# A change to a kernel

A Trainium2 kernel in Tile. Each change is traced through the code before it is run; then its result is given, and at the end why.

## The inputs

From the reference program:

~~~python
D_MODEL = 1024
BATCH = 1
SEQ = 256
DEPTH = 2
DEC_BATCH = 8
DEC_SEQ = 4
PAST_LEN = 2048
PAGE_SIZE = 128
HEAD_DIM = 128
DN_HEADS = 4
DN_DK = HEAD_DIM
DN_DV = HEAD_DIM
DN_QKV = 2 * DN_HEADS * DN_DK + DN_HEADS * DN_DV
CONV_W = 4
RET_HEADS = 4
RET_DK = HEAD_DIM
RET_DV = HEAD_DIM
RET_WIDTH = RET_HEADS * RET_DV
ROPE_BASE = 10000.0
ML_HEADS = 4
ML_DK = HEAD_DIM
ML_DV = HEAD_DIM
ML_WIDTH = ML_HEADS * ML_DV
D_FF = 4 * D_MODEL
CHUNK = 64
DEEPNORM_ALPHA = (2 * DEPTH) ** 0.25
DEEPNORM_BETA = (8 * DEPTH) ** -0.25
LN_EPS = 1e-5
RMS_EPS = 1e-6
PROJ_SIZES = (DN_QKV, DN_HEADS * DN_DV, DN_HEADS, DN_HEADS,
              RET_HEADS * RET_DK, RET_HEADS * RET_DK, RET_WIDTH, RET_WIDTH,
              ML_HEADS * ML_DK, ML_HEADS * ML_DK, ML_WIDTH, ML_WIDTH, ML_HEADS, ML_HEADS,
              3 * D_MODEL)
PROJ_WIDTH = sum(PROJ_SIZES)
kernel_name = 'hybrid_deltanet_retention_mlstm_step'
~~~

The reference program's inputs, by name, type and shape:

~~~text
x_prompt: float32 [1, 256, 1024]
x_sample: float32 [8, 4, 1024]
state_dn_conv: float32 [2, 8, 3, 1536]
state_dn_S: float32 [2, 8, 4, 128, 128]
state_ret_R: float32 [2, 8, 4, 128, 128]
state_ml_C: float32 [2, 8, 4, 128, 128]
state_ml_n: float32 [2, 8, 4, 128]
state_ml_m: float32 [2, 8, 4]
w_in: float32 [2, 1024, 9232]
dn_conv_w: float32 [2, 4, 1536]
dn_A_log: float32 [2, 4]
dn_dt_bias: float32 [2, 4]
dn_norm_w: float32 [2, 128]
ml_i_bias: float32 [2, 4]
ml_f_bias: float32 [2, 4]
ml_norm_w: float32 [2, 512]
w_br_a: float32 [2, 512, 1024]
w_br_b: float32 [2, 512, 1024]
w_br_c: float32 [2, 512, 1024]
w_out: float32 [2, 1024, 1024]
ln1_g: float32 [2, 1024]
ln1_b: float32 [2, 1024]
w_ff1: float32 [2, 1024, 4096]
w_ff2: float32 [2, 4096, 1024]
ln2_g: float32 [2, 1024]
ln2_b: float32 [2, 1024]
~~~

## The kernel

This version passes the check below. Parts that the changes do not touch are left out, as marked.

~~~python
from contextlib import nullcontext
import numpy as np
import concourse.bass as bass
import concourse.tile as tile
from concourse import mybir
from concourse._compat import with_exitstack
F32 = mybir.dt.float32
F32R = mybir.dt.float32r
BF16 = mybir.dt.bfloat16
I32 = mybir.dt.int32
AF = mybir.ActivationFunctionType
ALU = mybir.AluOpType
AX = mybir.AxisListType
PSUM = bass.MemoryType.PSUM
DRAM = bass.MemoryType.DRAM
AHEAD_IN = (0, 0, 0, 0, 1, 2, 3, 4, 5)
AHEAD_FF = (0, 0, 0, 0, 0, 0, 0, 0, 5)
GROUP = 3
FILL_C = (3, 3, 2, 3)
FILL_T = (12, 8, 8)
FILL_M = (4, 4, 4)
FILL_Q = (72, 8, 8, 2)
FILL_X = (8, 11, 10, 9, 8, 8, 10, 10, 9)
P = 128
D = 1024
T = 288
TP = 256
NB = 8
NS = 4
H = 4
L = 2
DFF = 4096
ALPHA = (2 * L) ** 0.25
LN_EPS = 1e-5
RMS_EPS = 1e-6
PAST = 2048
BIG = 1e30
SEG = {}
# ... lines 39 to 44 left out
CVW = 315
SB0 = 259
CONST = {}
_W = 0
for _n, _s in (("rm", T), ("mrst", T), ("sgn", 1), ("dsel", 64), ("kdec", 9), ("qdec", 1), ("stk", 10), ("ohbh", 32),
               ("gsel", 44),
               ("cos", T), ("sin", T), ("rdiag", 512), ("roff", 512), ("rsam", 128), ("ohr", 256), ("m32", 128),
               ("m128", 128), ("cm16", 128)):
    CONST[_n] = (_W, _s)
    _W += _s
CONST_W = _W
def host_consts():
    c = np.zeros((P, CONST_W), np.float32)
    def put(n, a):
        o, s = CONST[n]
        c[:, o:o + s] = a
# ... lines 61 to 63 left out
    pos = np.concatenate([np.arange(TP), np.tile(PAST + np.arange(NS), NB)]).astype(np.float32)
# ... lines 65 to 74 left out
    for h in range(H):
        rd[:, h] = np.where(t >= s, np.exp((t - s) * lg[h] * (t >= s)), 0.0) * ks
        ro[:, h] = np.exp((t + P - s) * lg[h]) * ks
    put("rdiag", rd.reshape(P, -1))
    put("roff", ro.reshape(P, -1))
    hh, tok = np.arange(P) // 32, np.arange(P) % 32
    bb, tt = tok // NS, tok % NS
    same = (hh[:, None] == hh[None, :]) & (bb[:, None] == bb[None, :])
    le = same & (tt[:, None] <= tt[None, :])
    put("rsam", np.where(le, np.exp((tt[None, :] - tt[:, None]) * lg[hh][:, None] * le), 0.0) * ks)
    put("ohr", np.broadcast_to((np.arange(NB)[:, None] == (np.arange(32) // NS)[None, :]).reshape(1, -1), (P, 256)))
    put("ohbh", ((bb[:, None] == np.arange(NB)[None, :])[:, :, None]
                 & (hh[:, None] == np.arange(H)[None, :])[:, None, :]).reshape(P, 32))
    put("m32", (s // 32 == t // 32) & (s // 16 > t // 16))
    put("m128", s // 32 > t // 32)
    rm = np.ones((P, T))
    rm[:, 0] = 0
    rm[:, TP::NS] = 0
    rm[64:96, P] = 0
    put("rm", rm)
    mr = np.zeros((P, T))
    mr[:, 0] = -BIG
    mr[:, TP::NS] = -BIG
    put("mrst", mr)
    kd = np.zeros((P, 9))
# ... lines 100 to 117 left out
    stk = np.zeros((P, 10))
# ... lines 119 to 140 left out
    eye16 = np.tile(np.eye(16, dtype=np.float32).reshape(1, 256), (72, 1))
    return c, m.reshape(P, -1), sel, lgam, np.eye(P, dtype=np.float32), eye16
CHUNKS = ("dq", "dk", "dv", "z", "rq", "rk", "rv", "rg", "mq", "mk", "mv", "mo", "g")
# ... lines 144 to 148 left out
VECS = {}
_V = 0
# ... lines 151 to 154 left out
VEC_W = _V
def tiles_of(w, kt, cw):
    l, k, n = w.shape
    w = w.reshape(l, k // (kt * P), kt, P, n // cw, cw)
    return np.ascontiguousarray(w.transpose(0, 1, 4, 3, 2, 5)).reshape(l, k // (kt * P), n // cw, P, kt * cw)
def device_arrays(inp):
# ... lines 161 to 178 left out
        st = i[n].reshape(L, 4, 8, P, P).transpose(0, 1, 3, 2, 4)
# ... lines 180 to 182 left out
    v = np.zeros((L, P, VEC_W), np.float32)
    def put(n, a):
        o, s = VECS[n]
        v[:, :, o:o + s] = a
# ... lines 187 to 203 left out
OUTS = (("y", (P, 8 * T)), ("o_conv", (L, P, 12 * 27)), ("p_S", (L, P, 512)), ("p_R", (L, P, 512)),
        ("p_C", (L, P, 512)), ("o_n", (L, P, 36)), ("o_m", (L, 4, 9)), ("s_S", (L, 4, P, 8 * P)),
        ("s_R", (L, 4, P, 8 * P)), ("s_C", (L, 4, P, 8 * P)))
def results_of(r):
    asc = np.ascontiguousarray
    y = asc(r["y"].reshape(P, 8, T).transpose(2, 1, 0)).reshape(T, D)
    cv = r["o_conv"].reshape(L, P, 12, 27).transpose(0, 3, 2, 1).reshape(L, 27, 1536)
    n = r["o_n"].transpose(0, 2, 1)
    m = r["o_m"]
    ps = [asc(r[k].reshape(L, P, H, P).transpose(0, 2, 1, 3)).reshape(L, 1, H, P, P) for k in ("p_S", "p_R", "p_C")]
    ss = [asc(r[k].reshape(L, 4, P, 8, P).transpose(0, 1, 3, 2, 4)).reshape(L, NB, H, P, P)
          for k in ("s_S", "s_R", "s_C")]
    return (y[:TP].reshape(1, TP, D), y[TP:].reshape(NB, NS, D),
            asc(cv[:, :3]).reshape(L, 1, 3, 1536), *ps, asc(n[:, :4]).reshape(L, 1, H, P),
            asc(m[:, :, 0]).reshape(L, 1, H),
            asc(cv[:, 3:]).reshape(L, NB, 3, 1536), *ss, asc(n[:, 4:]).reshape(L, NB, H, P),
            asc(m[:, :, 1:].transpose(0, 2, 1)))
@with_exitstack
def tile_trunk(ctx, tc, a):
    nc = tc.nc
    GAM4 = host_consts()[3]
    V, S, G, PE, SP = nc.vector, nc.scalar, nc.gpsimd, nc.tensor, nc.sync
    def pool(name, bufs, **k):
        return ctx.enter_context(tc.tile_pool(name=name, bufs=bufs, **k))
    cp = pool("cp", 1)
    wp = pool("wp", 4)
    xp = pool("xp", 1)
    bp = pool("bp", 18)
    rp = pool("rp", 9)
    hp = pool("hp", 7)
    kp = pool("kp", 1)
    pmm = pool("pmm", 3, space=PSUM)
    pmx = pool("pmx", 5, space=PSUM)
    dp = pool("dp", 1, space=DRAM)
    cnt = [0]
    def nm(s):
        cnt[0] += 1
        return f"{s}_{cnt[0]}"
    def B(name, dt=F32):
        return bp.tile([P, 1260], dt, tag="B", name=nm(name))
    def u9(tl):
        return tl[:, :1152].rearrange("p (u s) -> p u s", s=P)
    def h4(tl):
        return tl[:, :1152].rearrange("p (h t) -> p h t", t=T)
    def HT(name, dt=F32):
        return hp.tile([P, 512], dt, tag="H", name=nm(name))
    def R(name, dt=F32):
        return rp.tile([P, T], dt, tag="R", name=nm(name))
    def PX(name):
        return pmx.tile([P, 512], F32, tag="px", name=nm(name))
    def PM(name):
        return pmm.tile([P, 512], F32, tag="pm", name=nm(name))
    def K(name, *shape, dt=F32, bufs=None):
        kw = {} if bufs is None else {"bufs": bufs}
        return kp.tile([P] + list(shape), dt, tag=name, name=nm(name), **kw)
    XF = xp.tile([P, 8, T], F32, tag="XF", name=nm("XF"))
    XH = xp.tile([P, 8, T + 2], F32R, tag="XH", name=nm("XH"))
    XL = xp.tile([P, 8, T + 2], F32R, tag="XL", name=nm("XL"))
    ones = cp.tile([P, P], F32, name="ones")
    V.memset(ones, 1.0 / 128.0)
    RB = cp.tile([P, T], F32R, name="RB")
    V.memset(RB.bitcast(F32), 0.0)
    vec = cp.tile([P, L, VEC_W], F32, name="vec")
    ident = cp.tile([P, P], F32, name="ident")
    cst = cp.tile([P, CONST_W], F32, name="cst")
    msk = cp.tile([P, 7, P], BF16, name="msk")
    selr = cp.tile([P, 8], F32, name="selr")
    sel = cp.tile([P, 8], F32R, name="sel")
    def C(n):
        o, s_ = CONST[n]
        return cst[:, o:o + s_]
    def VEC(l, n_, i, n=1):
        o = VECS[n_][0] + i
        return vec[:, l, o:o + n]
    def split(dst_h, dst_l, src, scale=None):
        if scale is None:
            S.copy(dst_h, src)
            V.tensor_tensor(dst_l, src, dst_h.bitcast(F32), op=ALU.subtract)
        else:
            S.activation(dst_h, src, AF.Copy, scale=scale)
            V.scalar_tensor_tensor(dst_l, src, scale, dst_h.bitcast(F32), op0=ALU.mult, op1=ALU.subtract)
    class Stream:
        def __init__(self, blocks, KT):
            self.blocks, self.KT, self.after = list(blocks), KT, None
            self.ready = []
        def get(self, where="W", parts=1):
            if not self.ready:
                KT = self.KT
                sw = 1024 // KT
                r = wp.tile([P, KT, sw], F32, tag="wr", name=nm("wr"))
# ... lines 294 to 297 left out
                if where == "W":
                    hi = wp.tile([P, KT, sw], F32R, tag="wh", name=nm("wh"), bufs=3)
                    lo = wp.tile([P, KT, sw], F32R, tag="wl", name=nm("wl"), bufs=3)
# ... lines 301 to 308 left out
    def mm3(ps, hi, lo, xh, xl, start=True, stop=True):
        KT = len(xh)
        for k in range(KT):
            PE.matmul(ps, hi[:, k, :], xh[k], start=start and k == 0, stop=False)
            PE.matmul(ps, hi[:, k, :], xl[k], start=False, stop=False)
            PE.matmul(ps, lo[:, k, :], xh[k], start=False, stop=stop and k == KT - 1)
    def mm3_group(pss, tiles, xh, xl, ks=range(8)):
        for k in ks:
            for ps, (hi, lo) in zip(pss, tiles):
                PE.matmul(ps, hi[:, k, :], xh[k], start=k == 0, stop=False)
                PE.matmul(ps, hi[:, k, :], xl[k], start=False, stop=False)
                PE.matmul(ps, lo[:, k, :], xh[k], start=False, stop=k == 7)
    def rsqrt(out, x, shape):
        f = (lambda n_: K(f"{n_}{shape[0]}", *shape))
        y, t_ = f("rsy"), f("rst")
        V.tensor_scalar(y.bitcast(I32), x.bitcast(I32), 1, None, op0=ALU.logical_shift_right)
        V.tensor_scalar(y.bitcast(I32), y.bitcast(I32), -1, 0x5F1FFFF9, op0=ALU.mult, op1=ALU.add)
        V.tensor_tensor(t_, y, y, op=ALU.mult)
        V.tensor_tensor(t_, t_, x, op=ALU.mult)
        V.tensor_scalar(t_, t_, -0.703952253, 0.703952253 * 2.38924456, op0=ALU.mult, op1=ALU.add)
        V.tensor_tensor(y, y, t_, op=ALU.mult)
        V.tensor_tensor(t_, y, y, op=ALU.mult)
        V.tensor_tensor(t_, t_, x, op=ALU.mult)
        u_ = f("rsu")
        V.tensor_scalar(u_, t_, 0.375, -1.25, op0=ALU.mult, op1=ALU.add)
        V.tensor_tensor(u_, u_, t_, op=ALU.mult)
        V.scalar_tensor_tensor(out, u_, 1.875, y, op0=ALU.add, op1=ALU.mult)
    def bc(col, n):
        return col.unsqueeze(2).to_broadcast([col.shape[0], col.shape[1], n])
    def bcm(m, n):
        return m.unsqueeze(1).to_broadcast([P, n, m.shape[1]])
    GRP = ((0, 4), (4, 8), (8, 9))
    def transpose9(src_p, src_s, evac):
        for g, (u0, u1) in enumerate(GRP):
            ps = PX("tp")
            for u in range(u0, u1):
                src = src_p(u // 4, u % 4) if u < 8 else src_s
                PE.transpose(ps[:, (u - u0) * P:(u - u0 + 1) * P], src, ident)
            evac(u0, u1, ps[:, :(u1 - u0) * P].rearrange("p (u s) -> p u s", s=P))
    def sumsq(dst, src9):
        sq = u9(B("sq"))
        S.activation(sq, src9, AF.Square)
        V.tensor_reduce(dst, sq, axis=AX.X, op=ALU.add)
    ps = PX("warm")
    for _ in range(14):
        PE.matmul(ps[:, :T], RB[:, :P], RB, start=True, stop=True)
# ... lines 355 to 360 left out
            tiles0 = [first_st.get("B", 2)]
    def in_stream(l, seg, n):
        return Stream([a["w_in"][l, CH0[seg] + i] for i in range(n)], 8)
    def gate_weights(l):
        gw = R("gw")[:, :TP].rearrange("p (k c) -> p k c", k=8)
        SP.dma_start(gw.rearrange("p k c -> p (k c)"), a["w_gate"][l])
        return gw
    def prefetch_in(l):
        sk, sv = in_stream(l, "dk", 4), in_stream(l, "dv", 4)
        got, gw = [], []
        def at(f):
            if f == 2:
                gw.append(gate_weights(l))
            n = AHEAD_IN[f]
            while len(got) < n:
                got.append((sk if len(got) < 4 else sv).get("B"))
            return got[:GROUP], (got[GROUP:], sv, gw[0] if gw else None)
        return at
    tiles0 += [first_st.get("B", 2), first_st.get("B", 2)]
# ... lines 380 to 382 left out
        ps = PM("pj")
# ... lines 384 to 386 left out
    for l in range(L):
# ... lines 388 to 390 left out
        def tick(n=1):
            while later and n:
                later.pop(0)()
                n -= 1
        def proj(seg, fn, st=None, done=(), n=4):
            st = in_stream(l, seg, n) if st is None else st
            for j in range(n):
                if j < len(done):
                    fn(j, done[j])
                    continue
                hi, lo = st.get()
                ps = PM("pj")
                mm3(ps[:, :T], hi, lo, xh, xl)
                fn(j, ps[:, :T])
                tick()
        class Filler:
            def __init__(self, seg, ev):
                self.st, self.ev, self.j, self.k = in_stream(l, seg, 4), ev, 0, 0
                self.done = self.then = None
# ... lines 410 to 432 left out
        def paced(fill, ms, f):
            if not ms:
                return f()
            with tc.issue_after(pe_last[0].ins):
                ins = fill(0, ms)
            with tc.issue_after(ins.ins) if ins is not None else nullcontext():
                return f()
# ... lines 440 to 452 left out
        def silu_gate(seg, fill=False):
            ZG = h4(B("ZG"))
            def ev(j, ps):
                S.activation(ZG[:, j, :], ps, AF.Tanh, scale=0.5)
                V.scalar_tensor_tensor(ZG[:, j, :], ZG[:, j, :], 1.0, ps, op0=ALU.add, op1=ALU.mult)
            if fill:
                return ZG, Filler(seg, ev)
            proj(seg, ev)
            return ZG
        def tproj(seg, scale=None, fill=False):
            X_ = h4(B(seg))
            def ev(j, ps):
                if scale is None:
                    S.copy(X_[:, j, :], ps)
                else:
                    S.activation(X_[:, j, :], ps, AF.Copy, scale=scale)
            if fill:
                return X_, Filler(seg, ev)
            proj(seg, ev)
            return X_
        def sample_of(X_, name):
            s_ = K(name, H, 32, bufs=1)
            V.tensor_copy(s_, X_[:, :, TP:T])
            return s_.rearrange("p h t -> p (h t)")
        def rotary(X_):
            Y_ = h4(B("rot"))
            SP.dma_start(Y_[0:64], X_[64:128])
            SP.dma_start(Y_[64:128], X_[0:64])
            V.tensor_tensor(X_, X_, bcm(C("cos"), 4), op=ALU.mult)
            G.tensor_tensor(Y_, Y_, bcm(C("sin"), 4), op=ALU.mult)
            V.tensor_tensor(X_, X_, Y_, op=ALU.add)
            return X_
        conv = {}
        cstate = K("cstate", T)
        SP.dma_start(cstate, a["cstate"][l])
        def conv_group(gi, seg, st=None, done=()):
            CV = B("CV")
            cv = CV[:, :4 * CVW].rearrange("p (h w) -> p h w", w=CVW)
            cvs = cv[:, :, SB0:SB0 + 56].rearrange("p h (b w) -> p h b w", w=7)
            G.memset(cv[:, :, 0:3], 0.0)
            G.tensor_copy(cvs[:, :, :, 0:3],
                          cstate[:, 96 * gi:96 * gi + 96].rearrange("p (h b w) -> p h b w", h=4, b=NB))
            def ev(j, ps):
                S.copy(cv[:, j, 3:SB0], ps[:, :TP])
                S.copy(cvs[:, j, :, 3:7], ps[:, TP:T].rearrange("p (b t) -> p b t", t=NS))
            proj(seg, ev, st, done)
            ncv = K("ncv", 4, 27)
            G.tensor_copy(ncv[:, :, 0:3], cv[:, :, SB0 - 3:SB0])
            G.tensor_copy(ncv[:, :, 3:27].rearrange("p h (b w) -> p h b w", w=3), cvs[:, :, :, 4:7])
            G.dma_start(a["o_conv"][l, :, 108 * gi:108 * gi + 108], ncv.rearrange("p h w -> p (h w)"))
            CO = B("CO")
            co = CO[:, :4 * CVW].rearrange("p (h w) -> p h w", w=CVW)
            n = CVW - 3
            G.memset(co[:, :, n:CVW], 0.0)
            for j in range(4):
                S.activation(co[:, j, :n], cv[:, j, 0:n], AF.Copy, scale=VEC(l, "conv", gi * 4 + j))
                for w in range(1, 4):
                    V.scalar_tensor_tensor(co[:, j, :n], cv[:, j, w:w + n], VEC(l, "conv", 12 * w + gi * 4 + j),
                                           co[:, j, :n], op0=ALU.mult, op1=ALU.add)
            S.activation(CV, CO, AF.Tanh, scale=0.5)
            V.scalar_tensor_tensor(CO, CV, 1.0, CO, op0=ALU.add, op1=ALU.mult)
# ... lines 514 to 517 left out
        GT = R("GT")
        ps = PX("gate")
# ... lines 520 to 524 left out
        ps = PX("gate")
# ... lines 526 to 543 left out
        U = R("U")
        V.tensor_scalar(U, GT, C("sgn"), None, op0=ALU.mult)
        E_ = R("E")
        S.activation(E_, U, AF.Abs)
        S.activation(E_, E_, AF.Exp, scale=-1.0)
        den = R("den")
        V.tensor_scalar(den, E_, 2.0, None, op0=ALU.add)
        V.reciprocal(den, den)
        V.tensor_tensor(E_, E_, den, op=ALU.mult)
        s2 = den
        V.tensor_tensor(s2, E_, E_, op=ALU.mult)
# ... lines 555 to 558 left out
        V.scalar_tensor_tensor(pl, pl, 1.0, E_, op0=ALU.add, op1=ALU.mult)
        V.tensor_scalar(U, U, 0.0, None, op0=ALU.max)
        V.scalar_tensor_tensor(U, pl, 2.0, U, op0=ALU.mult, op1=ALU.add)
        V.tensor_scalar(U, U, sc, None, op0=ALU.mult)
        CS = R("CS")
        V.tensor_tensor_scan(CS, C("rm"), U, 0.0, op0=ALU.mult, op1=ALU.add)
        Fr, gc = CS[32:36], CS[64:68]
        IT = R("IT")
# ... lines 567 to 578 left out
        LB = R("LB")
        def s84(ap):
            return ap[:, TP:T].rearrange("p (b t) -> p b t", t=NS)
# ... lines 582 to 603 left out
        rqs = sample_of(rq, "cs0")
# ... lines 605 to 614 left out
        ps = PX("dec")
        PE.matmul(ps[:, :64], ones, dr.rearrange("p i b h -> p (i b h)"), start=True, stop=True)
        fill(FILL_C[1])
        DEC = K("DEC", 2, 32)
        V.tensor_scalar(DEC.rearrange("p i x -> p (i x)"), ps[:, :64], 128.0, None, op0=ALU.mult)
        COL = K("COL", 8, 9)
        ps = PX("colp")
# ... lines 622 to 629 left out
        ps = PX("cols")
# ... lines 631 to 642 left out
        WX = K("WX", 2, H)
        S.activation(WX, ps[:, 2 * P:3 * P].rearrange("p (y x) -> p y x", x=32)[:, 1:3, 0:H], AF.Exp)
        EC = K("EC", 6, 9)
        S.activation(EC, COL[:, 2:8, :], AF.Exp)
        beta, acol, gcol = COL[:, 0, :], COL[:, 1, :], COL[:, 2, :]
        egc, emm, egl, ekw, ews = EC[:, 0, :], EC[:, 1, :], EC[:, 3, :], EC[:, 4, :], EC[:, 5, :]
        cd = K("cd", 3, 9)
        ngc, hb, be = cd[:, 0, :], cd[:, 1, :], cd[:, 2, :]
        V.tensor_scalar(ngc, gcol, -1.0, None, op0=ALU.mult)
        V.tensor_scalar(hb, beta, 0.5, None, op0=ALU.mult)
        V.tensor_tensor(be, beta, egc, op=ALU.mult)
        fill(FILL_T[0])
        ssqk = K("ssqk", 2, 9)
        co, cs_ = conv["dk"]
        KR = u9(B("KR"))
        transpose9(lambda c, h: co[:, h, c * P:(c + 1) * P], cs_, lambda u0, u1, ps: S.copy(KR[:, u0:u1], ps))
        sumsq(ssqk[:, 1], KR)
        rqk = K("rqk", 2, 9)
        V.tensor_scalar(ssqk[:, 1], ssqk[:, 1], 4.0 * RMS_EPS, None, op0=ALU.add)
        rsqrt(rqk[:, 1], ssqk[:, 1], [9])
        bsc = K("bsc", 2, 9)
        hbr, br2 = bsc[:, 0, :], bsc[:, 1, :]
        V.tensor_tensor(hbr, hb, rqk[:, 1], op=ALU.mult)
        V.tensor_tensor(br2, rqk[:, 1], rqk[:, 1], op=ALU.mult)
        V.tensor_tensor(be, be, br2, op=ALU.mult)
        V.tensor_tensor(br2, br2, beta, op=ALU.mult)
        def kt(u):
            return cs_ if u == 8 else co[:, u % 4, (u // 4) * P:(u // 4 + 1) * P]
        fill(FILL_T[1])
        co_v, cs_v = conv["dv"]
# ... lines 673 to 676 left out
        co_q, cs_q = conv["dq"]
        QS = u9(B("QS"))
# ... lines 679 to 684 left out
        def mm4(name, lhs, rhs, u0=0, u1=4):
            ps = PX(name)
            for u in range(u0, u1):
                pe_last[0] = PE.matmul(ps[:, (u - u0) * P:(u - u0 + 1) * P], lhs(u), rhs(u), start=True, stop=True)
            return ps[:, :(u1 - u0) * P].rearrange("p (u s) -> p u s", s=P)
        def rowmask(base, m, c, fresh_mask=True):
            ps = PX("rm")
            if m is not None:
                PE.matmul(ps, msk[:, 0, :], bcm(msk[:, m, :], 4), start=True, stop=False)
            for h in range(H):
                PE.matmul(ps[:, h * P:(h + 1) * P], sel[:, base + h:base + h + 1].to_broadcast([P, P]),
                          RB[:, c * P:(c + 1) * P], start=m is None and h == 0, stop=h == 3)
            return ps.rearrange("p (h t) -> p h t", t=P)
        def rowmask_s(base, m):
            ps = PX("rms")
            PE.matmul(ps[:, :P], msk[:, 0, :], msk[:, m, :], start=True, stop=False)
            for h in range(H):
                PE.matmul(ps[:, 32 * h:32 * h + 32], sel[:, base + h:base + h + 1].to_broadcast([P, P]),
                          RB[:, TP:T], start=False, stop=h == 3)
            return ps[:, :P]
        E2, E1 = u9(B("E2")), u9(B("E1"))
        egl1 = K("egl1", H)
        for c in range(2):
# ... lines 708 to 713 left out
            for h in range(H):
                S.activation(E1[:, 4 * c + h], ps[:, h, :], AF.Exp, bias=gcol[:, 4 * c + h:4 * c + h + 1], scale=-1.0)
            fill(FILL_M[0])
        ps = rowmask_s(0, 4)
        S.activation(E2[:, 8], ps, AF.Exp, bias=ngc[:, 8:9])
        ps = rowmask_s(0, 5)
        S.activation(E1[:, 8], ps, AF.Exp, bias=gcol[:, 8:9], scale=-1.0)
        G.tensor_tensor(E1, E1, bc(br2, P), op=ALU.mult)
        MM = E1
        for u0, u1 in GRP:
            ps = PX("G")
            for u in range(u0, u1):
                PE.matmul(ps[:, (u - u0) * P:(u - u0 + 1) * P], kt(u), kt(u), start=True, stop=True)
            fill(FILL_M[1])
            V.tensor_tensor(MM[:, u0:u1], E1[:, u0:u1], ps[:, :(u1 - u0) * P].rearrange("p (u s) -> p u s", s=P),
                            op=ALU.mult)
        for c in range(2):
            ps = mm4("KQ", lambda u: kt(u), lambda u: co_q[:, u % 4, c * P:(c + 1) * P], 4 * c, 4 * c + 4)
            V.tensor_tensor(E2[:, 4 * c:4 * c + 4], E2[:, 4 * c:4 * c + 4], ps, op=ALU.mult)
        fill(FILL_M[2])
        ps = PX("KQs")
        PE.matmul(ps[:, :P], cs_, cs_q, start=True, stop=True)
        V.tensor_tensor(E2[:, 8], E2[:, 8], ps[:, :P], op=ALU.mult)
        PT = E2
        KP = KR
        G.tensor_tensor(KP, KR, bc(egl, P), op=ALU.mult)
        md = dp.tile([P, 9, P], F32, tag=f"md{l}", name=f"md{l}")
        qd = dp.tile([8, 16, 9, 16], F32, tag=f"qd{l}", name=f"qd{l}")
        SP.dma_start(md, MM)
        MC = R("MC")[:, :256].rearrange("p (i j) -> p i j", j=16)
        XC = R("XC")[:, :256].rearrange("p (i j) -> p i j", j=16)
# ... lines 745 to 747 left out
        TC = R("TC")
        for j in range(15):
            n = 15 - j
            tv = TC[:72, :n * (j + 1)].rearrange("p (i j) -> p i j", j=j + 1)
            V.tensor_tensor(tv, MC[:72, j + 1:16, j:j + 1].to_broadcast([72, n, j + 1]),
                            XC[:72, j:j + 1, 0:j + 1].to_broadcast([72, n, j + 1]), op=ALU.mult)
            V.tensor_tensor(XC[:72, j + 1:16, 0:j + 1], XC[:72, j + 1:16, 0:j + 1], tv, op=ALU.subtract)
        for b in range(8):
            SP.dma_start(qd[b].rearrange("i u j -> u i j"), XC[9 * b:9 * b + 9])
        qc = R("qc")[:, :144].rearrange("p (u j) -> p u j", j=16)
        SP.dma_start(qc, qd.rearrange("b i u j -> (b i) u j"))
        def qmask(qs_ap):
            m_ = B("qm")[:, :1024].rearrange("p (h b t) -> p h b t", h=H, b=NB)
            q4 = qs_ap.rearrange("p (h t) -> p h t", h=H)
            G.tensor_tensor(m_, q4.unsqueeze(2).to_broadcast([P, H, NB, 32]),
                            C("ohr").rearrange("p (b t) -> p b t", b=NB).unsqueeze(1).to_broadcast([P, H, NB, 32]),
                            op=ALU.mult)
            return m_
        def load_state(name, q, w=P):
            t_ = B("S")[:, :8 * w]
            SP.dma_start(t_, a[name][l, q])
            return t_.rearrange("p (i v) -> p i v", v=w)
        def cross(ps, qm, st, q, w=P):
            for i in range(8):
                b, h = 2 * q + i // 4, i % 4
                PE.matmul(ps[32 * h:32 * h + 32, :w], qm[:, h, b, :], st[:, i, :],
                          start=b == 0, stop=b == NB - 1, tile_position=(0, 32 * h))
        def stack(src, side, w=None):
            x = HT("sx")
            S.copy(x.rearrange("p (a r s) -> p a r s", r=4, s=8),
                   src.rearrange("p (a s) -> p a s", s=8).unsqueeze(2).to_broadcast([P, 16, 4, 8]))
            ps = PX("stk")
            for h in range(H):
                PE.transpose(ps[:, h * P:(h + 1) * P], x[:, h * P:(h + 1) * P], ident)
            hi, xb = HT("sh", F32R), HT("sb")
            c_, b_ = C("stk")[:, 2 * side:2 * side + 1], C("stk")[:, 2 * side + 1:2 * side + 2]
            if w is None:
                S.copy(hi, ps)
                S.activation(xb, ps, AF.Copy, scale=b_)
            else:
                V.tensor_tensor(xb.rearrange("p (h s) -> p h s", s=P), ps.rearrange("p (h s) -> p h s", s=P), bc(w, P),
                                op=ALU.mult)
                S.copy(hi, xb)
                S.activation(xb, xb, AF.Copy, scale=b_)
            V.scalar_tensor_tensor(hi, hi.bitcast(F32), c_, xb, op0=ALU.mult, op1=ALU.add)
            return hi
        def kexp(src):
            return stack(src, 0).rearrange("p (h k) -> p h k", h=H)
        def vexp(src, w):
            v_ = stack(src, 1, w).rearrange("p (h v) -> p h v", h=H)
            m_ = B("vx", F32R)[:, :1024].rearrange("p (h b v) -> p h b v", h=H, b=2)
            for b_ in range(2):
                G.tensor_scalar(m_[:, :, b_, :], v_.bitcast(F32), C("stk")[:, 4 + b_:5 + b_], None, op0=ALU.mult)
            return m_
        def update(st, q, kx, vx, dec, out):
            st = st[:, :, :P]
            pre = not isinstance(dec, list)
            if pre:
                G.tensor_tensor(st, st, bc(dec[:, 8 * q:8 * q + 8], P), op=ALU.mult)
            s4 = st.rearrange("p (b h) v -> p b h v", h=H)
            for hh in range(2):
                ps = PX("up")
                for h in (2 * hh, 2 * hh + 1):
                    o_ = ps[:, (h % 2) * TP:(h % 2) * TP + TP]
                    PE.matmul(o_, kx[32 * q:32 * q + 32, h, :], vx[32 * q:32 * q + 32, h].rearrange("p b v -> p (b v)"),
                              start=True, stop=True, tile_position=(32 * q, 0))
                pv = ps.rearrange("p (h b v) -> p b h v", b=2, v=P)
                for h in (2 * hh, 2 * hh + 1):
                    if not pre:
                        V.scalar_tensor_tensor(s4[:, :, h, :], s4[:, :, h, :], dec[h], pv[:, :, h % 2, :],
                                               op0=ALU.mult, op1=ALU.add)
                if pre:
                    hs = s4[:, :, 2 * hh:2 * hh + 2, :]
                    V.tensor_tensor(hs, hs, pv, op=ALU.add)
            SP.dma_start(out[l, q].rearrange("p (i v) -> p i v", v=P), st)
        OBs = [None] * 3
        def finish(OT, sig, gate, w, bi, u0, u1):
            n = u1 - u0
            O_ = OT[:, u0:u1]
            OB = OBs[bi] = gate
            ss = K(f"fss{n}", n)
            sq = u9(B("sq"))[:, :n] if n > 1 else K("sq1", 1, P)
            S.activation(sq, O_, AF.Square)
            V.tensor_reduce(ss, sq, axis=AX.X, op=ALU.add)
            if sig is not None:
                V.tensor_tensor(ss, ss, sig[:, u0:u1], op=ALU.mult)
                V.tensor_tensor(ss, ss, sig[:, u0:u1], op=ALU.mult)
            V.tensor_scalar(ss, ss, 1.0 / P, RMS_EPS, op0=ALU.mult, op1=ALU.add)
            r_ = K(f"fr{n}", n)
            rsqrt(r_, ss, [n])
            if sig is not None:
                V.tensor_tensor(r_, r_, sig[:, u0:u1], op=ALU.mult)
            V.tensor_scalar(r_, r_, 0.5, None, op0=ALU.mult)
            V.tensor_tensor(O_, O_, bc(r_, P), op=ALU.mult)
            def rest():
                for c in ((0, 1) if n > 1 else (2,)):
                    ps = PX("tp")
                    if c < 2:
                        for h in range(H):
                            PE.transpose(ps[:, h * P:(h + 1) * P], OT[:, 4 * c + h], ident)
                        sl = slice(c * P, (c + 1) * P)
                        p_ = ps.rearrange("p (h t) -> p h t", t=P)
                    else:
                        PE.transpose(ps[:, :P], OT[:, 8], ident)
                        sl = slice(TP, T)
                        p_ = ps[:, :P].rearrange("p (h t) -> p h t", t=32)
                    if w is not None:
                        V.scalar_tensor_tensor(OB[:, :, sl], p_, w, gate[:, :, sl], op0=ALU.mult, op1=ALU.mult)
                    else:
                        V.tensor_tensor(OB[:, :, sl], p_, gate[:, :, sl], op=ALU.mult)
            return rest
# ... lines 859 to 861 left out
        RK = u9(B("RK"))
        transpose9(lambda c, h: rk[:, h, c * P:(c + 1) * P], rks,
                   lambda u0, u1, ps: V.tensor_tensor(RK[:, u0:u1], ps, bc(C("kdec")[:, u0:u1], P), op=ALU.mult))
        def blocks3(kt, ks, qt, qs, evac):
            for i, (s_, t_) in enumerate(((0, 0), (1, 1), (0, 1))):
                evac(i, mm4("sc", lambda u: kt[:, u, s_ * P:(s_ + 1) * P], lambda u: qt[:, u, t_ * P:(t_ + 1) * P]))
            ps = PX("scs")
            PE.matmul(ps[:, :P], ks, qs, start=True, stop=True)
            evac(3, ps[:, :P].unsqueeze(1))
        RP = [HT("RP").rearrange("p (u s) -> p u s", s=P) for _ in range(3)] + [K("RPs", 1, P)]
        rmask = [C("rdiag"), C("rdiag"), C("roff"), C("rsam")]
        blocks3(rk, rks, rq, rqs, lambda i, ps: V.tensor_tensor(
            RP[i], ps, rmask[i].rearrange("p (u s) -> p u s", s=P), op=ALU.mult))
        RV = u9(B("RV"))
        transpose9(lambda c, h: rv[:, h, c * P:(c + 1) * P], rvs, lambda u0, u1, ps: S.copy(RV[:, u0:u1], ps))
        qm = qmask(rqs)
        vx, kx = vexp(rvs, C("stk")[:, 6:10]), kexp(rks)
        OR = u9(B("OR"))
        ps = mm4("o0", lambda u: RP[0][:, u], lambda u: RV[:, u])
        S.copy(OR[:, 0:4], ps)
        ps = PX("o1")
        for h in range(H):
            PE.matmul(ps[:, h * P:(h + 1) * P], RP[2][:, h], RV[:, h], start=True, stop=False)
            PE.matmul(ps[:, h * P:(h + 1) * P], RP[1][:, h], RV[:, 4 + h], start=False, stop=True)
        S.copy(OR[:, 4:8], ps.rearrange("p (u s) -> p u s", s=P))
        ps = PX("R2")
        for h in range(H):
# ... lines 889 to 895 left out
        ps = PX("rcr")
# ... lines 897 to 902 left out
        ps = PX("ros")
# ... lines 904 to 911 left out
        fin_rp()
        fin_r = finish(OR, None, gg, None, 1, 8, 9)
        QL = u9(B("QL"))
        G.tensor_tensor(QL.rearrange("p u (k j) -> p u k j", j=16), qc.unsqueeze(2).to_broadcast([P, 9, 8, 16]),
                        C("cm16").rearrange("p (k j) -> p k j", j=16).unsqueeze(1).to_broadcast([P, 9, 8, 16]),
                        op=ALU.mult)
        Q16 = u9(B("Q16"))
        V.transpose(Q16, QL)
        E32 = B("E32")[:, :1024].rearrange("p (u s) -> p u s", s=P)
        G.tensor_tensor(E32, MM[:, :8], bcm(C("m32"), 8), op=ALU.mult)
        E128 = MM
        G.tensor_tensor(E128[:, :8], MM[:, :8], bcm(C("m128"), 8), op=ALU.mult)
        Wt = E32
        for c in range(2):
            u0, u1 = 4 * c, 4 * c + 4
            ps = mm4("W", lambda u: E32[:, u], lambda u: Q16[:, u], u0, u1)
            S.copy(Wt[:, u0:u1], ps)
            ps = paced(fill, FILL_Q[1 + c], lambda: mm4("Q32", lambda u: QL[:, u], lambda u: Wt[:, u], u0, u1))
            V.tensor_tensor(Q16[:, u0:u1], Q16[:, u0:u1], ps, op=ALU.subtract)
        NT = E32
# ... lines 932 to 936 left out
        def solve(c, R0):
# ... lines 938 to 942 left out
            X = V0
            for it in range(3):
# ... lines 945 to 948 left out
                X = Xn
            return X
        fin_r()
        OT = u9(B("OT"))
        X0 = solve(0, R9[:, 0:4])
        ps = paced(fill, FILL_X[3], lambda: mm4("S1", lambda u: KP[:, u], lambda u: X0[:, u]))
        S1 = HT("S1").rearrange("p (u s) -> p u s", s=P)
        S.copy(S1, ps)
        ps = mm4("O0", lambda u: PT[:, u], lambda u: X0[:, u])
        S.copy(OT[:, 0:4], ps)
        ps = mm4("kS", lambda u: kt(4 + u), lambda u: S1[:, u])
# ... lines 960 to 962 left out
        ps = mm4("qS", lambda u: co_q[:, u, P:TP], lambda u: S1[:, u])
# ... lines 964 to 966 left out
        ps = paced(fill, FILL_X[8], lambda: mm4("O1", lambda u: PT[:, 4 + u], lambda u: X1[:, u]))
        V.tensor_tensor(OT[:, 4:8], qs_, ps, op=ALU.add)
        ps = mm4("S2", lambda u: KP[:, 4 + u], lambda u: X1[:, u])
        S2 = HT("S2").rearrange("p (u s) -> p u s", s=P)
        for h in range(H):
            V.scalar_tensor_tensor(S2[:, h], S1[:, h], egl1[:, h:h + 1], ps[:, h], op0=ALU.mult, op1=ALU.add)
        G.dma_start(a["p_S"][l], S2.rearrange("p h v -> p (h v)"))
        while zfill.j < 4:
            fill(1)
        fin_dp = finish(OT, rqk[:, 0], zg, VEC(l, "dnn", 0), 0, 0, 8)
        km, qm = qmask(cs_), qmask(cs_q)
        kx = kexp(cs_)
        fill(64)
        mqs = sample_of(mq, "cs0")
        mk = tproj("mk", scale=float(P) ** -0.5)
        mks = sample_of(mk, "cs1")
# ... lines 983 to 985 left out
        MK = u9(B("MK"))
        transpose9(lambda c, h: mk[:, h, c * P:(c + 1) * P], mks,
                   lambda u0, u1, ps: V.tensor_tensor(MK[:, u0:u1], ps, bc(ekw[:, u0:u1], P), op=ALU.mult))
        MP = [HT("MP").rearrange("p (u s) -> p u s", s=P) for _ in range(3)] + [K("MPs", 1, P)]
        for i, (s_, t_, m) in enumerate(((0, 0, 3), (1, 1, 3), (0, 1, None))):
# ... lines 991 to 993 left out
        ps = rowmask_s(4, 6)
        S.activation(MP[3][:, 0], ps, AF.Exp, bias=acol[:, 8:9], scale=-1.0)
        blocks3(mk, mks, mq, mqs, lambda i, ps: V.tensor_tensor(MP[i], MP[i], ps, op=ALU.mult))
        W1 = P + 1
        MV = B("MV")[:, :9 * W1].rearrange("p (u s) -> p u s", s=W1)
        G.memset(MV[:, :, P:W1], 1.0)
        transpose9(lambda c, h: mv[:, h, c * P:(c + 1) * P], mvs, lambda u0, u1, ps: S.copy(MV[:, u0:u1, :P], ps))
        qm_m = qmask(mqs)
        vx_m, kx_m = vexp(mvs, WX[:, 1]), kexp(mks)
        OM = u9(B("OM"))
        dn = K("dn", 9)
        def px3(name):
            return PX(name)[:, :3 * W1].rearrange("p (u s) -> p u s", s=W1)
# ... lines 1007 to 1023 left out
        def den_(u0, u1):
            S.activation(dn[:, u0:u1], dn[:, u0:u1], AF.Abs)
            V.tensor_tensor(dn[:, u0:u1], dn[:, u0:u1], emm[:, u0:u1], op=ALU.max)
            V.reciprocal(dn[:, u0:u1], dn[:, u0:u1])
# ... lines 1028 to 1045 left out
        MG = h4(B("mgate"))
        def ev_mo(j, ps):
            S.activation(MG[:, j, :], ps, AF.Tanh, scale=0.5)
            V.tensor_scalar(MG[:, j, :], MG[:, j, :], 1.0, VEC(l, "mln", j), op0=ALU.add, op1=ALU.mult)
        st_mo = in_stream(l, "mo", 4)
        def mo_tile(j):
            hi, lo = st_mo.get()
            ps = PM("pj")
            mm3(ps[:, :T], hi, lo, xh, xl)
            ev_mo(j, ps[:, :T])
        mo_tile(0)
        ps = PX("Xs")
# ... lines 1058 to 1061 left out
        ps = PX("Os")
        PE.matmul(ps[:, :P], PT[:, 8], Xs, start=True, stop=True)
        V.tensor_tensor(OT[:, 8], t2, ps[:, :P], op=ALU.add)
        ps = PX("XsT")
# ... lines 1066 to 1072 left out
        fin_mp = finish(OM, dn, MG, None, 2, 0, 8)
        for q in range(4):
            later.append(lambda q=q: update(sts[q], q, kx, vx, DEC[:, 0], a["s_S"]))
        ps = PX("mcr")
        for q in range(4):
            st = load_state("state_ml_C", q, W1)
            cross(ps, qm_m, st, q, w=W1)
            later.append(lambda st=st, q=q: update(st, q, kx_m, vx_m, DEC[:, 1], a["s_C"]))
        t2 = K("smp", W1, bufs=3)
        S.activation(t2, ps[:, :W1], AF.Copy, scale=ews[:, 8:9])
        ps = PX("mos")
        PE.matmul(ps[:, :W1], MP[3][:, 0], MV[:, 8], start=True, stop=True)
# ... lines 1085 to 1089 left out
        MG_ = [h4(B("mg")) for _ in range(2)]
        for n_, (bi, wn) in enumerate(((1, "w_br_b"), (0, "w_br_a"), (2, "w_br_c"))):
            TG = [h4(B("tg")) for _ in range(2)]
# ... lines 1093 to 1102 left out
            OH, OL = h4(B("OH", F32R)), h4(B("OL", F32R))
# ... lines 1104 to 1116 left out
        MH = [h4(B("mh", F32R)) for _ in range(2)]
        ML_ = [h4(B("ml", F32R)) for _ in range(2)]
        for f in range(8):
            split(MH[f // 4][:, f % 4, :], ML_[f // 4][:, f % 4, :], MG_[f // 4][:, f % 4, :], scale=0.5)
        def layer_norm(tiles, Y4, base0, shift, gname, bname, prefetch):
# ... lines 1122 to 1127 left out
            for f, ps in enumerate(tiles):
# ... lines 1129 to 1131 left out
                if f == 0:
# ... lines 1133 to 1143 left out
                    if not last:
                        nXH = xp.tile([P, 8, T + 2], F32R, tag="XH", name=nm("XH"))
                        nXL = xp.tile([P, 8, T + 2], F32R, tag="XL", name=nm("XL"))
# ... lines 1147 to 1189 left out
            nXF = xp.tile([P, 8, T], F32, tag="XF", name=nm("XF"))
# ... lines 1191 to 1203 left out
            XF, XH, XL = nXF, nXH, nXL
# ... lines 1205 to 1231 left out
        def base_x(y, ps):
            V.scalar_tensor_tensor(y, XF[:, 0, :], ALPHA, ps, op0=ALU.mult, op1=ALU.add)
        def shift_x(Cb, ins):
            for f0, f1 in ((1, 3), (3, 5), (5, 8)):
                V.scalar_tensor_tensor(XF[:, f0:f1, :], XF[:, f0:f1, :], ALPHA, bcm(Cb, f1 - f0), op0=ALU.mult,
                                       op1=ALU.subtract)
            return [XF[:, f, :] for f in range(8)]
        def prefetch_ff():
            st = Stream([a["w_ff1"][l, i] for i in range(16)], 8)
            got = []
            def at(f):
                n = AHEAD_FF[f]
                while len(got) < n:
                    got.append(st.get("B"))
                return got[:GROUP], (got[GROUP:], st)
            return at
        YO = [h4(B("yo")) for _ in range(2)]
        pre, (pre2, ff_st), ff_after = layer_norm(out_tiles(), YO, base_x, shift_x, "ln1_g", "ln1_b", prefetch_ff)
        xh = [XH[:, k, :T] for k in range(8)]
        xl = [XL[:, k, :T] for k in range(8)]
        AC = [h4(B("ac")) for _ in range(2)]
        def ff_tiles():
            for half in range(2):
                FH = [h4(B("fh", F32R)) for _ in range(4)]
                FL = [h4(B("fl", F32R)) for _ in range(4)]
                def act(j, ps):
                    r_ = R("relu")
                    S.activation(r_, ps, AF.Relu)
                    V.scalar_tensor_tensor(r_, ps, 0.0, r_, op0=ALU.max, op1=ALU.mult)
                    split(FH[j // 4][:, j % 4, :], FL[j // 4][:, j % 4, :], r_)
# ... lines 1262 to 1295 left out
        def base_ff(y, ps):
            V.tensor_tensor(y, y, ps, op=ALU.add)
        def shift_ff(Cb, ins):
            for i, f0, f1 in ((0, 1, 4), (1, 0, 4)):
                V.tensor_tensor(AC[i][:, f0:f1, :], AC[i][:, f0:f1, :], bcm(Cb, f1 - f0), op=ALU.subtract)
            return [AC[f // 4][:, f % 4, :] for f in range(8)]
# ... lines 1302 to 1304 left out
def kernel(**inputs):
# ... lines 1306 to 1310 left out
    for n, v in arrays.items():
        a[n[3:]] = nc.dram_tensor(n, v.shape, mybir.dt.from_np(v.dtype), kind="ExternalInput").ap()
    for n, shape in OUTS:
        a[n] = nc.dram_tensor(f"out_{n}", shape, F32, kind="ExternalOutput").ap()
# ... lines 1315 to 1319 left out
~~~

## The check

Each version is built for the chip and then run in the instruction-level simulator with its race detector on. The run must end, and the outputs must be finite and agree with the reference within bounds. A version can fail by a data race, a semaphore race, a deadlock, NaN or inf, wrong values, a read of memory that it has not written, or a refusal by the build. The simulator fills memory that was never written with NaN and refuses most reads of bytes that still belong to an earlier tile. Tile gives a tile its slot at its first write; tiles of one tag take their slots in the order in which the code first writes them, while other ready work may be reordered; a deadlock over slots is found when the kernel is built.

## Change 1, to the kernel above

~~~diff
--- before.py
+++ after.py
@@ -48,7 +48,7 @@
 _W = 0
 for _n, _s in (("rm", T), ("mrst", T), ("sgn", 1), ("dsel", 64), ("kdec", 9), ("qdec", 1), ("stk", 10), ("ohbh", 32),
                ("gsel", 44),
-               ("cos", T), ("sin", T), ("rdiag", 512), ("roff", 512), ("rsam", 128), ("ohr", 256), ("m32", 128),
+               ("cos", T), ("sin", T), ("rdiag", 512), ("roff", 512), ("rsam", 128), ("m32", 128),
                ("m128", 128), ("cm16", 128)):
     CONST[_n] = (_W, _s)
     _W += _s
@@ -82,7 +82,6 @@
     same = (hh[:, None] == hh[None, :]) & (bb[:, None] == bb[None, :])
     le = same & (tt[:, None] <= tt[None, :])
     put("rsam", np.where(le, np.exp((tt[None, :] - tt[:, None]) * lg[hh][:, None] * le), 0.0) * ks)
-    put("ohr", np.broadcast_to((np.arange(NB)[:, None] == (np.arange(32) // NS)[None, :]).reshape(1, -1), (P, 256)))
     put("ohbh", ((bb[:, None] == np.arange(NB)[None, :])[:, :, None]
                  & (hh[:, None] == np.arange(H)[None, :])[:, None, :]).reshape(P, 32))
     put("m32", (s // 32 == t // 32) & (s // 16 > t // 16))
@@ -228,7 +227,7 @@
     cp = pool("cp", 1)
     wp = pool("wp", 4)
     xp = pool("xp", 1)
-    bp = pool("bp", 18)
+    bp = pool("bp", 16)
     rp = pool("rp", 9)
     hp = pool("hp", 7)
     kp = pool("kp", 1)
@@ -261,6 +260,9 @@
     XL = xp.tile([P, 8, T + 2], F32R, tag="XL", name=nm("XL"))
     ones = cp.tile([P, P], F32, name="ones")
     V.memset(ones, 1.0 / 128.0)
+    QM = [cp.tile([P, H, T], F32, name=f"QM{i}") for i in range(2)]
+    for m_ in QM:
+        G.memset(m_, 0.0)
     RB = cp.tile([P, T], F32R, name="RB")
     V.memset(RB.bitcast(F32), 0.0)
     vec = cp.tile([P, L, VEC_W], F32, name="vec")
@@ -345,10 +347,6 @@
                 src = src_p(u // 4, u % 4) if u < 8 else src_s
                 PE.transpose(ps[:, (u - u0) * P:(u - u0 + 1) * P], src, ident)
             evac(u0, u1, ps[:, :(u1 - u0) * P].rearrange("p (u s) -> p u s", s=P))
-    def sumsq(dst, src9):
-        sq = u9(B("sq"))
-        S.activation(sq, src9, AF.Square)
-        V.tensor_reduce(dst, sq, axis=AX.X, op=ALU.add)
     ps = PX("warm")
     for _ in range(14):
         PE.matmul(ps[:, :T], RB[:, :P], RB, start=True, stop=True)
@@ -479,7 +477,7 @@
             SP.dma_start(Y_[0:64], X_[64:128])
             SP.dma_start(Y_[64:128], X_[0:64])
             V.tensor_tensor(X_, X_, bcm(C("cos"), 4), op=ALU.mult)
-            G.tensor_tensor(Y_, Y_, bcm(C("sin"), 4), op=ALU.mult)
+            V.tensor_tensor(Y_, Y_, bcm(C("sin"), 4), op=ALU.mult)
             V.tensor_tensor(X_, X_, Y_, op=ALU.add)
             return X_
         conv = {}
@@ -490,15 +488,15 @@
             cv = CV[:, :4 * CVW].rearrange("p (h w) -> p h w", w=CVW)
             cvs = cv[:, :, SB0:SB0 + 56].rearrange("p h (b w) -> p h b w", w=7)
             G.memset(cv[:, :, 0:3], 0.0)
-            G.tensor_copy(cvs[:, :, :, 0:3],
-                          cstate[:, 96 * gi:96 * gi + 96].rearrange("p (h b w) -> p h b w", h=4, b=NB))
+            S.copy(cvs[:, :, :, 0:3],
+                   cstate[:, 96 * gi:96 * gi + 96].rearrange("p (h b w) -> p h b w", h=4, b=NB))
             def ev(j, ps):
                 S.copy(cv[:, j, 3:SB0], ps[:, :TP])
                 S.copy(cvs[:, j, :, 3:7], ps[:, TP:T].rearrange("p (b t) -> p b t", t=NS))
             proj(seg, ev, st, done)
             ncv = K("ncv", 4, 27)
-            G.tensor_copy(ncv[:, :, 0:3], cv[:, :, SB0 - 3:SB0])
-            G.tensor_copy(ncv[:, :, 3:27].rearrange("p h (b w) -> p h b w", w=3), cvs[:, :, :, 4:7])
+            S.copy(ncv[:, :, 0:3], cv[:, :, SB0 - 3:SB0])
+            S.copy(ncv[:, :, 3:27].rearrange("p h (b w) -> p h b w", w=3), cvs[:, :, :, 4:7])
             G.dma_start(a["o_conv"][l, :, 108 * gi:108 * gi + 108], ncv.rearrange("p h w -> p (h w)"))
             CO = B("CO")
             co = CO[:, :4 * CVW].rearrange("p (h w) -> p h w", w=CVW)
@@ -654,9 +652,13 @@
         fill(FILL_T[0])
         ssqk = K("ssqk", 2, 9)
         co, cs_ = conv["dk"]
-        KR = u9(B("KR"))
-        transpose9(lambda c, h: co[:, h, c * P:(c + 1) * P], cs_, lambda u0, u1, ps: S.copy(KR[:, u0:u1], ps))
-        sumsq(ssqk[:, 1], KR)
+        KP, KS = u9(B("KP")), u9(B("KS"))
+        def ev_k(u0, u1, ps):
+            S.activation(KS[:, u0:u1], ps, AF.Square)
+            if u0 < 8:
+                V.tensor_tensor(KP[:, u0:u1], ps, bc(egl[:, u0:u1], P), op=ALU.mult)
+        transpose9(lambda c, h: co[:, h, c * P:(c + 1) * P], cs_, ev_k)
+        V.tensor_reduce(ssqk[:, 1], KS, axis=AX.X, op=ALU.add)
         rqk = K("rqk", 2, 9)
         V.tensor_scalar(ssqk[:, 1], ssqk[:, 1], 4.0 * RMS_EPS, None, op0=ALU.add)
         rsqrt(rqk[:, 1], ssqk[:, 1], [9])
@@ -718,15 +720,15 @@
         S.activation(E2[:, 8], ps, AF.Exp, bias=ngc[:, 8:9])
         ps = rowmask_s(0, 5)
         S.activation(E1[:, 8], ps, AF.Exp, bias=gcol[:, 8:9], scale=-1.0)
-        G.tensor_tensor(E1, E1, bc(br2, P), op=ALU.mult)
         MM = E1
         for u0, u1 in GRP:
             ps = PX("G")
             for u in range(u0, u1):
                 PE.matmul(ps[:, (u - u0) * P:(u - u0 + 1) * P], kt(u), kt(u), start=True, stop=True)
             fill(FILL_M[1])
-            V.tensor_tensor(MM[:, u0:u1], E1[:, u0:u1], ps[:, :(u1 - u0) * P].rearrange("p (u s) -> p u s", s=P),
-                            op=ALU.mult)
+            for u in range(u0, u1):
+                V.scalar_tensor_tensor(MM[:, u], E1[:, u], br2[:, u:u + 1], ps[:, (u - u0) * P:(u - u0 + 1) * P],
+                                       op0=ALU.mult, op1=ALU.mult)
         for c in range(2):
             ps = mm4("KQ", lambda u: kt(u), lambda u: co_q[:, u % 4, c * P:(c + 1) * P], 4 * c, 4 * c + 4)
             V.tensor_tensor(E2[:, 4 * c:4 * c + 4], E2[:, 4 * c:4 * c + 4], ps, op=ALU.mult)
@@ -735,8 +737,6 @@
         PE.matmul(ps[:, :P], cs_, cs_q, start=True, stop=True)
         V.tensor_tensor(E2[:, 8], E2[:, 8], ps[:, :P], op=ALU.mult)
         PT = E2
-        KP = KR
-        G.tensor_tensor(KP, KR, bc(egl, P), op=ALU.mult)
         md = dp.tile([P, 9, P], F32, tag=f"md{l}", name=f"md{l}")
         qd = dp.tile([8, 16, 9, 16], F32, tag=f"qd{l}", name=f"qd{l}")
         SP.dma_start(md, MM)
@@ -756,12 +756,10 @@
             SP.dma_start(qd[b].rearrange("i u j -> u i j"), XC[9 * b:9 * b + 9])
         qc = R("qc")[:, :144].rearrange("p (u j) -> p u j", j=16)
         SP.dma_start(qc, qd.rearrange("b i u j -> (b i) u j"))
-        def qmask(qs_ap):
-            m_ = B("qm")[:, :1024].rearrange("p (h b t) -> p h b t", h=H, b=NB)
-            q4 = qs_ap.rearrange("p (h t) -> p h t", h=H)
-            G.tensor_tensor(m_, q4.unsqueeze(2).to_broadcast([P, H, NB, 32]),
-                            C("ohr").rearrange("p (b t) -> p b t", b=NB).unsqueeze(1).to_broadcast([P, H, NB, 32]),
-                            op=ALU.mult)
+        def qmask(qs_ap, i):
+            m_ = QM[i]
+            V.tensor_copy(m_.rearrange("p h (b w) -> p h b w", w=36)[:, :, :, 0:NS],
+                          qs_ap.rearrange("p (h b t) -> p h b t", h=H, b=NB))
             return m_
         def load_state(name, q, w=P):
             t_ = B("S")[:, :8 * w]
@@ -770,7 +768,7 @@
         def cross(ps, qm, st, q, w=P):
             for i in range(8):
                 b, h = 2 * q + i // 4, i % 4
-                PE.matmul(ps[32 * h:32 * h + 32, :w], qm[:, h, b, :], st[:, i, :],
+                PE.matmul(ps[32 * h:32 * h + 32, :w], qm[:, h, 32 * b:32 * b + 32], st[:, i, :],
                           start=b == 0, stop=b == NB - 1, tile_position=(0, 32 * h))
         def stack(src, side, w=None):
             x = HT("sx")
@@ -797,13 +795,11 @@
             v_ = stack(src, 1, w).rearrange("p (h v) -> p h v", h=H)
             m_ = B("vx", F32R)[:, :1024].rearrange("p (h b v) -> p h b v", h=H, b=2)
             for b_ in range(2):
-                G.tensor_scalar(m_[:, :, b_, :], v_.bitcast(F32), C("stk")[:, 4 + b_:5 + b_], None, op0=ALU.mult)
+                S.activation(m_[:, :, b_, :], v_.bitcast(F32), AF.Copy, scale=C("stk")[:, 4 + b_:5 + b_])
             return m_
         def update(st, q, kx, vx, dec, out):
             st = st[:, :, :P]
             pre = not isinstance(dec, list)
-            if pre:
-                G.tensor_tensor(st, st, bc(dec[:, 8 * q:8 * q + 8], P), op=ALU.mult)
             s4 = st.rearrange("p (b h) v -> p b h v", h=H)
             for hh in range(2):
                 ps = PX("up")
@@ -816,9 +812,11 @@
                     if not pre:
                         V.scalar_tensor_tensor(s4[:, :, h, :], s4[:, :, h, :], dec[h], pv[:, :, h % 2, :],
                                                op0=ALU.mult, op1=ALU.add)
-                if pre:
-                    hs = s4[:, :, 2 * hh:2 * hh + 2, :]
-                    V.tensor_tensor(hs, hs, pv, op=ALU.add)
+                        continue
+                    for b in range(2):
+                        i = 8 * q + 4 * b + h
+                        V.scalar_tensor_tensor(s4[:, b, h, :], s4[:, b, h, :], dec[:, i:i + 1], pv[:, b, h % 2, :],
+                                               op0=ALU.mult, op1=ALU.add)
             SP.dma_start(out[l, q].rearrange("p (i v) -> p i v", v=P), st)
         OBs = [None] * 3
         def finish(OT, sig, gate, w, bi, u0, u1):
@@ -874,7 +872,7 @@
             RP[i], ps, rmask[i].rearrange("p (u s) -> p u s", s=P), op=ALU.mult))
         RV = u9(B("RV"))
         transpose9(lambda c, h: rv[:, h, c * P:(c + 1) * P], rvs, lambda u0, u1, ps: S.copy(RV[:, u0:u1], ps))
-        qm = qmask(rqs)
+        qm = qmask(rqs, 0)
         vx, kx = vexp(rvs, C("stk")[:, 6:10]), kexp(rks)
         OR = u9(B("OR"))
         ps = mm4("o0", lambda u: RP[0][:, u], lambda u: RV[:, u])
@@ -912,15 +910,15 @@
         fin_rp()
         fin_r = finish(OR, None, gg, None, 1, 8, 9)
         QL = u9(B("QL"))
-        G.tensor_tensor(QL.rearrange("p u (k j) -> p u k j", j=16), qc.unsqueeze(2).to_broadcast([P, 9, 8, 16]),
+        V.tensor_tensor(QL.rearrange("p u (k j) -> p u k j", j=16), qc.unsqueeze(2).to_broadcast([P, 9, 8, 16]),
                         C("cm16").rearrange("p (k j) -> p k j", j=16).unsqueeze(1).to_broadcast([P, 9, 8, 16]),
                         op=ALU.mult)
         Q16 = u9(B("Q16"))
         V.transpose(Q16, QL)
         E32 = B("E32")[:, :1024].rearrange("p (u s) -> p u s", s=P)
-        G.tensor_tensor(E32, MM[:, :8], bcm(C("m32"), 8), op=ALU.mult)
+        V.tensor_tensor(E32, MM[:, :8], bcm(C("m32"), 8), op=ALU.mult)
         E128 = MM
-        G.tensor_tensor(E128[:, :8], MM[:, :8], bcm(C("m128"), 8), op=ALU.mult)
+        V.tensor_tensor(E128[:, :8], MM[:, :8], bcm(C("m128"), 8), op=ALU.mult)
         Wt = E32
         for c in range(2):
             u0, u1 = 4 * c, 4 * c + 4
@@ -974,7 +972,7 @@
         while zfill.j < 4:
             fill(1)
         fin_dp = finish(OT, rqk[:, 0], zg, VEC(l, "dnn", 0), 0, 0, 8)
-        km, qm = qmask(cs_), qmask(cs_q)
+        km, qm = qmask(cs_, 0), qmask(cs_q, 1)
         kx = kexp(cs_)
         fill(64)
         mqs = sample_of(mq, "cs0")
@@ -998,7 +996,6 @@
         MV = B("MV")[:, :9 * W1].rearrange("p (u s) -> p u s", s=W1)
         G.memset(MV[:, :, P:W1], 1.0)
         transpose9(lambda c, h: mv[:, h, c * P:(c + 1) * P], mvs, lambda u0, u1, ps: S.copy(MV[:, u0:u1, :P], ps))
-        qm_m = qmask(mqs)
         vx_m, kx_m = vexp(mvs, WX[:, 1]), kexp(mks)
         OM = u9(B("OM"))
         dn = K("dn", 9)
@@ -1073,6 +1070,7 @@
         fin_mp = finish(OM, dn, MG, None, 2, 0, 8)
         for q in range(4):
             later.append(lambda q=q: update(sts[q], q, kx, vx, DEC[:, 0], a["s_S"]))
+        qm_m = qmask(mqs, 0)
         ps = PX("mcr")
         for q in range(4):
             st = load_state("state_ml_C", q, W1)
~~~

### Trace

1. The diff, hunk by hunk.
 - `ohr` (256 columns) leaves `CONST`, along with its `put`.
 - `bp` goes from 18 to 16 slots of [128, 1260] F32.
 - Two `QM` tiles, [128, 4, 288] F32, are added in `cp` and zeroed by gpsimd.
 - `sumsq` is removed.
 - The rotary sin product moves to VectorE; the conv state copies and `ncv` copies move to ScalarE.
 - `KR` is replaced by `KP` and `KS`, written from PSUM in `ev_k`.
 - The `br2` factor is folded into the `MM` product.
 - `qmask` writes `QM[i]`, and `cross` slices it by `32 * b`.
 - `vexp` scales on ScalarE; `update` fuses decay and add.
 - `QL`, `E32` and `E128` move to VectorE; `qm_m` is built later.

2. Does the strided layout of `QM` reproduce the mask? 288 = 8·36, so the rearrange is legal. For batch b the copy fills columns 36b..36b+3 of each head, and `cross` reads 32b..32b+31.
 - b=0: data at 0..3, window 0..31, next data at 36: outside.
 - b=3: data at 108..111, window 96..127, so offset 12 = 4b. Neighbours at 72..75 and 144..147 are outside.
 - b=7: data at 252..255, window 224..255. The neighbour at 216..219 is outside.

 Offset 4b..4b+3 is where `ohr` had its ones (column // 4 == b). The windows end at column 255, inside 288. The lhsT is [128, 32], as before. The values match.

3. Who writes the zeros? `G.memset(m_, 0.0)` covers each whole tile once, and each `tensor_copy` rewrites only the same 32 cells per head. The zeros therefore survive three uses and both layers. The copy reads `qs_ap` as (h b t) with 4·8·4 = 128 columns, and its shape [P, 4, 8, 4] equals the destination's.

4. Can reuse of `QM[0]` overwrite a mask still wanted? The writes are `rqs`, then `cs_` as `km`, then `mqs` as `qm_m`.
 - The retention crosses come before the `km` write.
 - `qm_m` was built before the delta sample work and would have destroyed `km`; it now sits after `Xs`, `Os` and `fin_mp`, directly before the `mcr` loop. `qm` for `cs_q` has `QM[1]` to itself.
 - The next layer's write to `QM[0]` follows the `mcr` crosses in code. These are accesses to one live tile, so Tile's write-after-read tracking orders them.

 The crosses with `km` and `qm` are in left-out lines; `Xs` and `t2` are already consumed before the new `qm_m`, so those crosses precede it.

5. Is `mqs` still intact at the later read? It is `K("cs0", bufs=1)`. No printed line between its creation and the new `qmask(mqs, 0)` asks for `cs0`; the next printed request is `rqs` in the next layer. Intact on the printed lines.

6. `KP` and `KS`. `KS` receives all nine units through groups (0,4), (4,8), (8,9) before the full `tensor_reduce`. `KP[:, 8]` is never written. Readers: `S1` reads `KP[:, u]` for 0..3, and `S2` reads 4..7. The old full multiply by `egl` is gone, so nothing printed reads unit 8. `egl` is `EC[:, 3, :]`, written earlier. Both evacuations read one bank from ScalarE and VectorE; the Trainium skill's PSUM page says even two reads collide, but they are tracked accesses to the same tile and Tile serializes same-bank pairs.

7. Does anything still call `sumsq` or read `KR`? The printed calls are gone. The `QS` evacuation is in left-out lines, and the diff does not touch it. Its name matches the new `KS`, but that is not proof; this remains an open risk.

8. `MM`: the old result was (E1·br2)·ps. The new one is (E1[u]·br2[:, u])·ps[u], with u = 0..8 all covered. `br2` already carries `beta` by then. One PSUM tensor input and a [P, 1] SBUF scalar are legal. The in-place write has identical extents.

9. `update`: the old decay was index 8q + i with i = 4b + h. New `i = 8 * q + 4 * b + h`: q=0,b=0,h=0 gives 0; q=3,b=1,h=3 gives 31, the last of 32. `pv[:, b, h % 2, :]` is the right [128, 128] block. `continue` belongs to the list branch only, inside the h loop. Each state block is scaled and added once.

10. Engine moves. ScalarE copies of [P, 4, 8, 3] and [P, 4, 3] are SBUF to SBUF. `S.activation` into F32R with a [P, 1] scale has precedent in `split` for the output type, and the value is the same product. VectorE operands for `QL` have three free dimensions and start at partition 0. `E32` reads `MM` before `E128` overwrites it, in code order.

11. Space. Removed: 2·5056 + 1024 = 11136 bytes per partition (a `B` slot's 5040 bytes are padded to a multiple of 32). Added: 2·4608 = 9216. Net 1920 fewer.

12. Do 16 `B` slots suffice? Four `qm` tiles no longer come from `bp`.
 - At the fourth `mcr` state load, the live tiles are zg, gg, MG (3), OT and OM (2), `sts` (4), the delta vx and `vx_m` (2), MV (1) and four states: 16. Formerly `qm_m` made 17.
 - Around `mo_tile(0)` the candidates are zg, gg, MG, OT, OM, the R9 tile, Q16, PT, MV, `vx_m` and four states: 14. Formerly `km` and `qm` made two more, 17 or 18. The cut matches the two tiles removed.
 - At `KP`/`KS` there are two tiles, as with `KR` and `sq`. The retention stretch lost one `qm`, and its state loads are partly unseen.

13. Later slots. Branch tiles `OH`, `OL` follow the deferred updates, which free states as `tick` pops them; that loop is partly unseen. In `ff_tiles`, AC 2 + first half 8 leaves 6 slots, so the second half's last pair waits for the first half to be read. If those reads come earlier in code it only delays. The interleaving is left out, so no cycle can be shown.

14. Weighing. Arithmetic, shapes, mask zeros and mask reuse close. The riskiest new access is the overwrite of `QM[0]` by `qm_m`, closed by its move to just before `ps = PX("mcr")`. What is left is the exact fit of 16 slots and an unseen `sumsq` caller, neither of which shows a failure in printed code. The forecast is a pass.

Verdict before the run: it passes the check (chance of passing: 79 in 100).

### Result

The version passed the check. It also gave the right result on a Trainium2 chip.

## Why change 1 passed

A near version was refused by the build:

~~~text
ValueError: Not enough space for pool "kp" with 10.5625 kb per partition, max_allocated=0 in MemoryType.SB. There was 8 kb per partition left
  Pool allocated at kernel.py:226
  line 1314, in kernel: tile_trunk(tc, a)
~~~

From that version to this one:

~~~diff
--- before.py
+++ after.py
@@ -261,5 +261,5 @@
     ones = cp.tile([P, P], F32, name="ones")
     V.memset(ones, 1.0 / 128.0)
-    QM = [cp.tile([P, H, T], F32, name=f"QM{i}") for i in range(3)]
+    QM = [cp.tile([P, H, T], F32, name=f"QM{i}") for i in range(2)]
     for m_ in QM:
         G.memset(m_, 0.0)
@@ -973,5 +973,5 @@
             fill(1)
         fin_dp = finish(OT, rqk[:, 0], zg, VEC(l, "dnn", 0), 0, 0, 8)
-        km, qm = qmask(cs_, 1), qmask(cs_q, 2)
+        km, qm = qmask(cs_, 0), qmask(cs_q, 1)
         kx = kexp(cs_)
         fill(64)
@@ -997,5 +997,4 @@
         G.memset(MV[:, :, P:W1], 1.0)
         transpose9(lambda c, h: mv[:, h, c * P:(c + 1) * P], mvs, lambda u0, u1, ps: S.copy(MV[:, u0:u1, :P], ps))
-        qm_m = qmask(mqs, 0)
         vx_m, kx_m = vexp(mvs, WX[:, 1]), kexp(mks)
         OM = u9(B("OM"))
@@ -1072,4 +1071,5 @@
         for q in range(4):
             later.append(lambda q=q: update(sts[q], q, kx, vx, DEC[:, 0], a["s_S"]))
+        qm_m = qmask(mqs, 0)
         ps = PX("mcr")
         for q in range(4):
~~~

The tightest place is SBUF space. Each `cp.tile([P, H, T], F32, ...)` costs 4·288·4 = 4608 bytes per partition. The near version built three of them, and its message says `kp` needs 10.5625 kb where 8 kb is left, so 2.5625 kb (2624 bytes) is missing. `for i in range(2)` frees 4608 bytes and leaves 1984. The message and the code's shapes decide this.

Two masks must then serve four uses. `km, qm = qmask(cs_, 0), qmask(cs_q, 1)` puts `km` where the retention mask was. If `qm_m = qmask(mqs, 0)` had stayed before `vx_m, kx_m = ...`, it would have replaced `km` while the delta sample crosses, in left-out lines, probably still needed it (not run). It now stands directly before `ps = PX("mcr")`, after the `Xs` and `Os` products. The accesses are to one live tile, so the scheduler orders each write after the earlier reads.

The values hold because batch b's data sit at 36b to 36b+3 and `cross` reads 32b to 32b+31, so they land at offset 4b, with both neighbours outside the window and the memset zeros between them.

The trace in hindsight. The forecast was right. Steps 2 to 4 close the mask layout and its reuse, and step 11 the space. Its net of 1920 bytes fewer recounts correctly, and a third `QM` turns it into 2688 more. It did not form the total, so it did not show how close the limit was.
Step 12 is false in "Formerly `km` and `qm` made two more, 17 or 18": `qm_m` was built before `mo_tile(0)` and used after it, so it was a third mask tile in `bp` there.
Steps 4, 7, 12 and 13 rested partly on left-out lines. The result settles that no missing `sumsq` caller breaks the build, that 16 `B` slots suffice, and that `km` is not overwritten too early.

To carry over. When masks move from a rotating pool into permanent tiles, add up the bytes of the permanent tiles against the slots given up. If two tiles then serve several masks, check that each rewrite stands after the last read of the mask it replaces.
